# A change to a kernel

A Trainium2 kernel in Tile for eight cores. Each change is traced through the code before it is run; then its result is given, and at the end why.

## The inputs

From the reference program:

~~~python
D_MODEL = 1024
BATCH = 1
SEQ = 2048
DEPTH = 1
D_MIX = D_MODEL
D_RWKV = D_MIX // 2
D_CONV = D_MIX - D_RWKV
HEAD_SIZE = 64
N_RWKV_HEADS = D_RWKV // HEAD_SIZE
CONV_GROUPS = 8
CONV_WIDTH = 3
D_DECAY_LORA = 64
D_AAA_LORA = 64
D_GATE_LORA = 160
D_FF = -(-(8 * D_MODEL) // (3 * 256)) * 256
D_SHIFTED = 3 * D_RWKV + D_DECAY_LORA + D_AAA_LORA + D_GATE_LORA
D_IN = D_SHIFTED + 3 * D_CONV
LOG_DECAY_SCALE = 0.606531
RMS_EPS = 1e-6
GN_EPS = 64e-5
NORM_EPS = 1e-12
kernel_name = "hybrid_rwkv7_shortconv_encoder_block"
_drawn_inputs = setup_float32
def setup_float32(seed: int = 0) -> dict:
    key = jax.random.key(0)
    ks = jax.random.split(key, 32)
    def nrm(k, shape, scale):
        return jax.random.normal(k, shape, jnp.float32) * scale
    L = DEPTH
    return {
        "x": nrm(ks[0], (BATCH, SEQ, D_MODEL), 1.0),
        "norm1_w": 1.0 + nrm(ks[1], (L, D_MODEL), 0.02),
        "w_in": nrm(ks[2], (L, D_MODEL, D_IN), D_MODEL ** -0.5),
        "mu_shift": jax.random.uniform(ks[3], (L, D_SHIFTED), jnp.float32),
        "w_up_f": nrm(ks[4], (L, D_DECAY_LORA, D_RWKV), D_DECAY_LORA ** -0.5),
        "w0_f": nrm(ks[5], (L, D_RWKV), 1.0),
        "w_up_b": nrm(ks[6], (L, D_DECAY_LORA, D_RWKV), D_DECAY_LORA ** -0.5),
        "w0_b": nrm(ks[7], (L, D_RWKV), 1.0),
        "a_up_f": nrm(ks[8], (L, D_AAA_LORA, D_RWKV), D_AAA_LORA ** -0.5),
        "a0_f": nrm(ks[9], (L, D_RWKV), 0.5),
        "a_up_b": nrm(ks[10], (L, D_AAA_LORA, D_RWKV), D_AAA_LORA ** -0.5),
        "a0_b": nrm(ks[11], (L, D_RWKV), 0.5),
        "g_up": nrm(ks[12], (L, D_GATE_LORA, D_RWKV), D_GATE_LORA ** -0.5),
        "k_k": 0.85 + nrm(ks[13], (L, D_RWKV), 0.05),
        "k_a_f": 1.0 + nrm(ks[14], (L, D_RWKV), 0.05),
        "k_a_b": 1.0 + nrm(ks[15], (L, D_RWKV), 0.05),
        "r_k_f": nrm(ks[16], (L, N_RWKV_HEADS, HEAD_SIZE), 0.1),
        "r_k_b": nrm(ks[17], (L, N_RWKV_HEADS, HEAD_SIZE), 0.1),
        "gn_w": 1.0 + nrm(ks[18], (L, D_RWKV), 0.02),
        "gn_b": nrm(ks[19], (L, D_RWKV), 0.02),
        "conv_w": nrm(ks[20], (L, CONV_WIDTH, D_CONV), CONV_WIDTH ** -0.5),
        "w_out": nrm(ks[21], (L, D_MIX, D_MODEL), D_MIX ** -0.5),
        "norm2_w": 1.0 + nrm(ks[22], (L, D_MODEL), 0.02),
        "w_gate": nrm(ks[23], (L, D_MODEL, D_FF), D_MODEL ** -0.5),
        "w_up": nrm(ks[24], (L, D_MODEL, D_FF), D_MODEL ** -0.5),
        "w_down": nrm(ks[25], (L, D_FF, D_MODEL), D_FF ** -0.5),
        "norm_f_w": 1.0 + nrm(ks[26], (D_MODEL,), 0.02),
    }
def setup_float32(seed=0):
    import zlib
    import numpy as np
    out = dict(_drawn_inputs(seed))
    spreads = {}
    factors = {'k_k': 8.0,
     'k_a_f': 4.787,
     'k_a_b': 4.63,
     'gn_w': 8.0,
     'gn_b': 8.0,
     'norm2_w': 4.629,
     'norm_f_w': 2.801}
    for name, (base, spread) in spreads.items():
        noise = np.random.default_rng([zlib.crc32(name.encode()), seed]).standard_normal(out[name].shape)
        drawn = base * np.exp(spread * noise) if base else spread * noise
        out[name] = __import__('jax').numpy.asarray(drawn.astype(out[name].dtype))
    for name, factor in factors.items():
        out[name] = (out[name] * factor).astype(out[name].dtype)
    return out
def setup_inputs():
    return {k: jnp.asarray(v).astype(jnp.bfloat16) for k, v in setup_float32(0).items()}
~~~

## The kernel

This version passes the check below. Parts that the changes do not touch are left out, as marked.

~~~python
from concourse import mybir
from concourse.libnrt import PhysicalAddress, get_dma_mask_from_physical, logical_to_physical_core_id
import concourse.bass as bass
import concourse.tile as tile
BF = mybir.dt.bfloat16
F32 = mybir.dt.float32
AF = mybir.ActivationFunctionType
ALU = mybir.AluOpType
HC = 0.606531 / 2
GROUPS = [list(range(8))]
NS, NM, NQ = 22, 8, 11
def input_shard_spec():
    return {}
def kernel(tc, ins, outs):
    nc = tc.nc
    V, S, G, T = nc.vector, nc.scalar, nc.gpsimd, nc.tensor
    out_d = outs[0]
    ins = {k: v[tuple(slice(None) for _ in v.shape)] for k, v in ins.items()}
    def d2(name):
        ap = ins[name]
        return ap[0] if len(ap.shape) == 3 else ap
    persist = tc.alloc_tile_pool(name="persist", bufs=1)
    consts = persist
    left = "left"
    psum = tc.alloc_tile_pool(name="psum", bufs=1, space=bass.MemoryType.PSUM)
    def psj(name, shape=(128, 512), dt=F32):
        return psum.tile(list(shape), dt, name=name, tag="pj", bufs=2)
    def psy(name, shape=(128, 512), dt=F32):
        return psum.tile(list(shape), dt, name=name, tag="py", bufs=2)
    def psw(name, shape=(128, 512), dt=F32):
        return psum.tile(list(shape), dt, name=name, tag="pw", bufs=4)
    win_pool = tc.alloc_tile_pool(name="winp", bufs=1, side="right")
    wkv = tc.alloc_tile_pool(name="wkv", bufs=1)
    def P(name, shape, dt=BF):
        return persist.tile(list(shape), dt, name=name)
    def W(name, shape, dt=BF):
        n = 1
        for q in shape[1:]:
            n *= q
        n *= 2 if dt == BF else 4
        if n == 1024:
            return wkv.tile(list(shape), dt, name=name, tag='q', bufs=NQ)
        if n == 2048:
            return wkv.tile(list(shape), dt, name=name, tag="s", bufs=NS)
        if n == 4096:
            return wkv.tile(list(shape), dt, name=name, tag="m", bufs=NM)
        return wkv.tile(list(shape), dt, name=name)
    def WT(name, tag, bufs, shape, dt=BF):
        return wkv.tile(list(shape), dt, name=name, tag=tag, bufs=bufs)
# ... lines 50 to 56 left out
    wkv.tile([128, 512], BF, name="qfirst", tag="q", bufs=NQ)
# ... lines 58 to 77 left out
    def prow_load(eng, g, key, n, src, width=128):
        cols[key] = 64 * g + nrow[g]
        eng.dma_start(prow[g][nrow[g]:nrow[g] + n, 0:width], src)
        nrow[g] += n
    def vec(name):
        ap = ins[name]
        if name.startswith("r_k"):
            return ap[0].rearrange("h k -> (h k)")
        return ap[0] if len(ap.shape) == 2 else ap
    rows = lambda name: vec(name).rearrange("(r c) -> r c", c=128)
    mu = vec("mu_shift")
# ... lines 89 to 94 left out
    wkv_ = win_pool.tile([128, 2, 8, 516], BF, name="win_kv", tag="kv", bufs=1)
    def load_win(key, a, b):
        if key in "kv":
            t = wkv_[:, "kv".index(key), :, 0:512]
        else:
            t = win[key]
        nc.sync.dma_start(t[:], w_in[:, :, a:b])
        win[key] = t
    for key_, n_ in (("gc", 512), ("hh", 512), ("r", 512), ("gb", 512), ("lora", 288)):
        win[key_] = win_pool.tile([128, 8, n_], BF, name="win_" + key_, tag="w" + key_, bufs=1)
# ... lines 105 to 131 left out
    def asel(out, in_, pattern, base, cm, op, fill=0.0):
        G.affine_select(out=out, in_=in_, pattern=pattern, base=base, channel_multiplier=cm,
                        compare_op=op, fill=fill)
    ident = P("ident", [128, 128])
    asel(ident[:], ones[:], [[-1, 128]], 0, 1, ALU.is_equal)
    mtab = W("mtab", [2, 8], F32)
    G.memset(mtab[:], 1.0)
    asel(mtab[:], mtab[:], [[1, 8]], 0, -7, ALU.not_equal)
    mhalf = P("mhalf", [128, 4], F32)
    G.memset(mhalf[:], -0.5)
    epsg = P("epsg", [128, 1], F32)
    V.memset(epsg[:], 64e-5)
    epsr = P("epsr", [128, 1], F32)
    V.memset(epsr[:], 1e-6)
    tiny = P("tiny", [128, 1], F32)
    V.memset(tiny[:], 1e-30)
    def rms_rstd(out, ss, tmp, n):
        G.tensor_scalar(tmp, ss, 1.0 / 1024, 1e-6, ALU.mult, ALU.add)
        G.tensor_tensor(out, tmp, mhalf[0:tmp.shape[0], 0:n], ALU.pow)
    pid_v = V.partition_id()
    mask = W("mask", [2, 1], F32)
    V.tensor_copy(mask[:], mtab[:, bass.ds(pid_v, 1)])
    arsd = W("arsd", [128, 1], F32)
    S.activation(arsd[:], epsr[:], AF.Abs_reciprocal_sqrt)
    junk = W("junk", [128, 1024])
    junk_v = W("junk_v", [128, 1024])
# ... lines 158 to 162 left out
    rs1 = W("rs1", [128, 4], F32)
    rs_i = S.activation(rs1[:, 0:2], ss[:, 0:2], AF.Abs_reciprocal_sqrt, bias=epsr[:], scale=1.0 / 1024)
    with tc.issue_after(rs_i.ins):
        S.activation(junk[0:2], xh[:], AF.Square, accum_out=ss2h[0:2, 0:1])
    S.activation(rs1[0:2, 2:3], ss2h[0:2, 0:1], AF.Abs_reciprocal_sqrt, bias=epsr[0:2], scale=1.0 / 1024)
    xn = W("xn", [128, 2, 1024])
    V.tensor_scalar(xn[:, 0, :], x_sb[:, 0, :], rs1[:, 0:1], None, ALU.mult)
    xn_i = V.tensor_scalar(xn[:, 1, :], x_sb[:, 1, :], rs1[:, 1:2], None, ALU.mult)
    xhn = W("xhn", [2, 1024])
    pwarm = psy("pwarm", [128, 4, 128])
    def warm():
        T.matmul(pwarm[:], lhsT=ones[:], rhs=ones[:].unsqueeze(1).to_broadcast([128, 4, 128]), start=True, stop=True)
# ... lines 175 to 177 left out
    def cv_load(g):
        pcv = psj("pcv", [128, 64], BF)
        T.transpose(pcv[:], prow[g][:], ident[0:64, 0:64])
        V.tensor_copy(cv[:, 64 * g:64 * g + 64], pcv[:])
    def col(key, i=0):
        c = cols[key] + i
        return cv[:, c:c + 1]
    ia = tc.issue_after(xn_i.ins)
    ia.__enter__()
# ... lines 187 to 197 left out
    for kt in range(8):
        pt = psw("pt", [128, 256], BF)
        for t in range(2):
            r = T.transpose(pt[:, t * 128:(t + 1) * 128], xn[:, t, kt * 128:(kt + 1) * 128], ident[:])
        if kt % 2 == 0:
            V.tensor_scalar(hT[:, kt, 1:257], pt[:], col("norm1_w", kt), None, ALU.mult)
        else:
            ha = S.activation(hT[:, kt, 1:257], pt[:], AF.Copy, scale=col("norm1_w", kt))
            if kt % 4 == 3:
                with tc.issue_after(r.ins):
# ... lines 208 to 211 left out
    for kt in range(8):
        T.transpose(pth[:, kt, :], xhn[:, kt * 128:(kt + 1) * 128], ident[0:2, 0:2])
    c0 = cols["norm1_w"]
    V.tensor_tensor(hT[:, :, 0:258:257], pth[:], cv[:, c0:c0 + 8].unsqueeze(2).to_broadcast([128, 8, 2]), ALU.mult)
    bd = {1: ident}
    def blockones(b):
        t = W(f"bd{b}", [128, 128]) if b < 64 else P("bd64", [128, 128])
        asel(t[:], ones[:], [[-b, 128 // b], [0, b]], 0, 1, ALU.is_ge)
        asel(t[:], t[:], [[b, 128 // b], [0, b]], b - 1, -1, ALU.is_ge)
        bd[b] = t
# ... lines 222 to 229 left out
    cmat = W("cmat", [128, 128])
    V.scalar_tensor_tensor(cmat[:], bd[64][:], -1.0 / 64, ident[:], ALU.mult, ALU.add)
    j64 = P("j64", [128, 128])
    V.tensor_scalar(j64[:], bd[64][:], 1.0 / 64, None, ALU.mult)
    ia.__exit__(None, None, None)
    def proj(key, i, n=128, alloc=psj):
        ps = alloc("pj")
        for kt in range(8):
            T.matmul(ps[0:n, 0:258], lhsT=win[key][:, kt, i * 128:i * 128 + n], rhs=hT[:, kt, :],
                     start=(kt == 0), stop=(kt == 7))
        return ps
    pmt = [W(f"pmt{i}", [128, 256], F32) for i in range(3)]
    pmi = [0]
    def shifted(key, i, mi, out, n=128, eng=None, alloc=psj):
        ps = proj(key, i, n, alloc)
        pm = pmt[pmi[0] % 3]
        pmi[0] += 1
        if eng is None:
            S.activation(pm[0:n, :], ps[0:n, 1:257], AF.Copy, scale=nmu[0:n, mi:mi + 1])
        else:
            eng.tensor_scalar(pm[0:n, :], ps[0:n, 1:257], nmu[0:n, mi:mi + 1], None, ALU.mult)
        V.scalar_tensor_tensor(pm[0:n, :], ps[0:n, 0:256], hmu[0:n, mi:mi + 1], pm[0:n, :], ALU.mult, ALU.add)
        V.scalar_tensor_tensor(out, ps[0:n, 2:258], hmu[0:n, mi:mi + 1], pm[0:n, :], ALU.mult, ALU.add)
    sds = {}
    def shifted1(key, i, mi, out, eng=None):
        if i == 0:
            sds[key] = WT("sd_" + key, "sd", 2, [128, 4, 258])
        ps = proj(key, i)
        if eng is not None:
            eng.tensor_scalar(out[:, i, :], ps[:, 1:257], nmu[:, mi + i:mi + i + 1], None, ALU.mult)
            eng.tensor_scalar(sds[key][:, i, :], ps[:, 0:258], hmu[:, mi + i:mi + i + 1], None, ALU.mult)
            return
        S.activation(out[:, i, :], ps[:, 1:257], AF.Copy, scale=nmu[:, mi + i:mi + i + 1])
        S.activation(sds[key][:, i, :], ps[:, 0:258], AF.Copy, scale=hmu[:, mi + i:mi + i + 1])
    def shift_adds(out, key):
        sd = sds[key]
        V.tensor_tensor(out[:], out[:], sd[:, :, 0:256], ALU.add)
        V.tensor_tensor(out[:], out[:], sd[:, :, 2:258], ALU.add)
# ... lines 268 to 278 left out
    PT = [W(f"PT{d}", [128, 4, 4]) for d in range(2)]
# ... lines 280 to 283 left out
    def kproj(i):
        shifted("k", i, 4 + i, kT[:, i, :], alloc=(psj, psw)[i % 2])
        V.tensor_scalar(kkr[:, i, :], kT[:, i, :], col("k_k", i), None, ALU.mult)
        V.tensor_tensor(ksq[:, i, :], kkr[:, i, :], kkr[:, i, :], ALU.mult)
    def f_pa(d):
        for j in range(2):
            pa = psy("pa", [128, 2, 256])
            for a in range(2):
                hp = 2 * j + a
                T.matmul(pa[:, a, :], lhsT=aup[:, d, hp * 128:(hp + 1) * 128], rhs=lx[:], start=True, stop=True)
            S.activation(ta[d][:, 2 * j:2 * j + 2, :], pa[:], AF.Tanh, scale=0.5)
    aa = [W(f"aa{d}", [128, 4, 256]) for d in range(2)]
    def f_aa(d):
        V.tensor_scalar(aa[d][:], ta[d][:], 0.5, 0.5, ALU.mult, ALU.add)
        V.tensor_tensor(aa[d][:], aa[d][:], Pin[d][:], ALU.mult)
    def f_pw(d):
        for t in range(2):
            pw_ = psw("pw_")
            T.matmul(pw_[:], lhsT=txw[:, t * 128:(t + 1) * 128], rhs=wup[:, d, :], start=True, stop=True)
            S.activation(th[d][:, t, :], pw_[:], AF.Tanh, scale=0.5)
    last_pc = []
    def f_pc(d):
        for j in range(2):
            trid = tri["Ui" if d == 0 else "Di"]
            pc = psw("pc", [128, 2, 2, 128])
            for a in range(2):
                hp = 2 * j + a
                for t in range(2):
                    T.matmul(pc[:, a, t, :], lhsT=th[d][:, t, hp * 128:(hp + 1) * 128], rhs=trid[:], start=True, stop=False)
                    last_pc.append(T.matmul(pc[:, a, t, :], lhsT=ones[:], rhs=trid[:], start=False, stop=True))
            o = lambda q: q[:, 2 * j:2 * j + 2, :].rearrange("p a (t s) -> p a t s", t=2)
            S.activation(o(Pt[d]), pc[:], AF.Exp, scale=-HC)
# ... lines 316 to 343 left out
    for j in range(2):
        hs = slice(2 * j, 2 * j + 2)
        pss = psj("pss", [128, 2, 256])
        for a in range(2):
            for t in range(2):
                lastp = T.matmul(pss[:, a, t * 128:(t + 1) * 128], lhsT=nbb[:, t, 2 * j + a, :],
                         rhs=ident[:], start=True, stop=True)
        V.tensor_tensor(kk[:, hs, :], pss[:], kkr[:, hs, :], ALU.mult)
    f_pc(1)
# ... lines 353 to 355 left out
    def compact(out, blk):
        V.tensor_copy(out[0:64], blk[0:64, 0:64])
        V.tensor_copy(out[64:128], blk[64:128, 64:128])
# ... lines 359 to 365 left out
    cI = W("cI", [128, 64])
    compact(cI, ident)
    mK, mB, mL = [], [], []
    for d, (s_, i_, l_) in enumerate((("Us", "Ui", "Ds"), ("Ds", "Di", "Us"))):
# ... lines 370 to 390 left out
    hb_of = lambda hb: slice(hb * 64, hb * 64 + 64)
    hidx = lambda hb, hp: 2 * hp + hb
    D2 = range(2)
    ts_ = lambda t: slice(t * 8, t * 8 + 8)
    bc = lambda m: m[:].unsqueeze(1).to_broadcast([128, 8, 64])
    AR = [W(f"ar{d}", [128, 4, 2, 256]) for d in D2]
    bt = [W(f"bt{d}", [128, 4, 256]) for d in D2]
    NL = [W(f"nl{d}", [128, 16, 64]) for d in D2]
    Q = [W(f"q{d}", [128, 16, 64]) for d in D2]
    X = [W(f"xx{d}", [128, 16, 64]) for d in D2]
# ... lines 401 to 404 left out
    for d in D2:
# ... lines 406 to 410 left out
        for which in (1, 0):
            for hb in range(2):
# ... lines 413 to 420 left out
                if which == 0:
                    S.activation(dst, pg[:], AF.Copy, scale=-1.0)
                else:
                    V.tensor_tensor(dst, pg[:], nlev1[("Us", "Ds")[d]][:].unsqueeze(1).unsqueeze(1).to_broadcast([128, 2, 4, 64]), ALU.mult)
# ... lines 425 to 428 left out
    for d in D2:
        for t in range(2):
            pxt = psy("pxt", [128, 8, 64])
            for j in range(8):
                for cb in range(2):
                    T.matmul(pxt[hb_of(cb), j, :], lhsT=Q[d][hb_of(cb), t * 8 + j, :], rhs=cI[hb_of(cb), :], start=True, stop=True)
            S.activation(X[d][:, ts_(t), :], pxt[:], AF.Copy)
    kt_ = [WT(f"kt{d}", f"kt{d}", 1, [128, 4, 256]) for d in D2]
    RHS = [W(f"rhs{d}", [128, 16, 128]) for d in D2]
    Ktk = [W(f"ktk{d}", [128, 2, 512]) for d in D2]
    BA = [W(f"ba{d}", [128, 16, 128]) for d in D2]
    NK = [W(f"nk{d}", [128, 16, 128]) for d in D2]
    vc = W("vc", [128, 2, 512])
    oT = P("oT", [128, 8, 256])
    xg = WT("xg", "xg", 1, [128, 2, 256])
    ia = tc.issue_after(last.ins)
# ... lines 445 to 452 left out
    def f_kd(d):
        for hp in range(4):
            V.tensor_scalar(kd[d][:, hp, :], ta[d][:, hp, :], hka[:, 4 * d + hp:4 * d + hp + 1],
                            oka[:, 4 * d + hp:4 * d + hp + 1], ALU.mult, ALU.add)
        V.tensor_tensor(kd[d][:], kd[d][:], kT[:], ALU.mult)
        V.tensor_tensor(kt_[d][:], kd[d][:], Pin[d][:], ALU.mult)
        V.tensor_tensor(AR[d][:, :, 1, :], rT[:], Pt[d][:], ALU.mult)
    def f_nk(d, t, hb):
        u0 = t * 8 + hb * 4
        pg = psy("pg", [128, 4, 128])
        for hp in range(4):
            for cb in range(2):
                c = 2 * t + cb
                T.matmul(pg[hb_of(cb), hp, :], lhsT=kt_[d][hb_of(hb), hp, c * 64:(c + 1) * 64],
                         rhs=AR[d][hb_of(hb), hp, :, c * 64:(c + 1) * 64], start=True, stop=True)
        V.tensor_tensor(NK[d][:, u0:u0 + 4, :], pg[:], mK[d][:].unsqueeze(1).to_broadcast([128, 4, 128]), ALU.mult)
    def f_ba(d, hb):
        pg = psy("pgb", [128, 2, 4, 64])
        for t in range(2):
            for hp in range(4):
                for cb in range(2):
                    c = 2 * t + cb
                    T.matmul(pg[hb_of(cb), t, hp, :], lhsT=bt[d][hb_of(hb), hp, c * 64:(c + 1) * 64],
                             rhs=AR[d][hb_of(hb), hp, 1, c * 64:(c + 1) * 64], start=True, stop=True)
        V.tensor_tensor(BA[d][:].rearrange("p (t b h) c -> p t b h c", t=2, b=2)[:, :, hb, :, 64:128], pg[:],
                        mB[d][:, 64:128].unsqueeze(1).unsqueeze(1).to_broadcast([128, 2, 4, 64]), ALU.mult)
    def f_vc(t):
        pv = psy("pv")
        for i in range(4):
            T.matmul(pv[:, i * 128:(i + 1) * 128], lhsT=vT[:, i, t * 128:(t + 1) * 128], rhs=cmat[:], start=True, stop=True)
        S.activation(vc[:, t, :], pv[:], AF.Copy)
    def f_tr(d, t):
        pA = psy("pA", [128, 1024], BF)
        for hp in range(4):
            T.transpose(pA[:, hp * 128:(hp + 1) * 128], AR[d][:, hp, 0, t * 128:(t + 1) * 128], ident[:])
            T.transpose(pA[:, 512 + hp * 128:512 + (hp + 1) * 128], kt_[d][:, hp, t * 128:(t + 1) * 128], ident[:])
        rv = RHS[d][:, t * 8:(t + 1) * 8, :].rearrange("p (b h) c -> p h b c", b=2)
        V.tensor_copy(rv[:, :, :, 0:64], pA[:, 0:512].rearrange("p (h b c) -> p h b c", h=4, b=2))
        S.activation(Ktk[d][:, t, :], pA[:, 512:1024], AF.Copy)
    def f_trb(d, t):
        pB = psy("pB", [128, 512], BF)
        for hp in range(4):
            T.transpose(pB[:, hp * 128:(hp + 1) * 128], bt[d][:, hp, t * 128:(t + 1) * 128], ident[:])
        S.activation(BA[d][:, t * 8:(t + 1) * 8, 0:64].rearrange("p (b h) c -> p h b c", b=2),
                     pB[:].rearrange("p (h b c) -> p h b c", h=4, b=2), AF.Copy, scale=-1.0)
    def f_nv(d, t):
        pn = psy("pn", [128, 8, 64])
        for hb in range(2):
            for hp in range(4):
                u = t * 8 + hb * 4 + hp
                h = hidx(hb, hp)
                for cb in range(2):
                    T.matmul(pn[hb_of(cb), hb * 4 + hp, :], lhsT=NK[d][hb_of(cb), u, 0:64],
                             rhs=vc[hb_of(cb), t, h * 64:(h + 1) * 64], start=True, stop=True)
        S.activation(RHS[d][:, t * 8:(t + 1) * 8, 64:128], pn[:], AF.Copy)
    cvs = {}
    def f_gc(i):
        pgc = proj("gc", i)
        cvs[i] = WT(f"gc{i}", "gc", 2, [128, 258])
        S.activation(cvs[i][:], pgc[:, 0:258], AF.Copy)
    def f_hh(i):
        phh = proj("hh", i)
        uu = WT(f"uu{i}", "uu", 2, [128, 258])
        V.tensor_tensor(uu[:], phh[:, 0:258], cvs[i][:], ALU.mult)
        cvt = WT(f"cvt{i}", "cvt", 2, [128, 256], F32)
        S.activation(cvt[:], uu[:, 0:256], AF.Copy, scale=col("conv", i))
        V.scalar_tensor_tensor(cvt[:], uu[:, 1:257], col("conv", 4 + i), cvt[:], ALU.mult, ALU.add)
        V.scalar_tensor_tensor(cvt[:], uu[:, 2:258], col("conv", 8 + i), cvt[:], ALU.mult, ALU.add)
        cvs[i] = cvt
    def f_gb(i):
        pgb = proj("gb", i)
        V.tensor_tensor(oT[:, 4 + i, :], pgb[:, 1:257], cvs[i][:], ALU.mult)
    def f_xg(q):
        n = (128, 32)[q]
        shifted("lora", 1 + q, 13 + q, xg[0:n, q, :], n=n)
        S.activation(sg[0:n, q, :], xg[0:n, q, :], AF.Tanh, scale=0.5)
        V.tensor_scalar(sg[0:n, q, :], sg[0:n, q, :], 0.5, 0.5, ALU.mult, ALU.add)
    def shift_adds_after(out, key):
        with tc.issue_after(last.ins):
            shift_adds(out, key)
    def conv(i):
        f_gc(i)
        f_hh(i)
        f_gb(i)
    ee, e2, gs, gw, zz = (W("late" + q, [128, 4, 256]) for q in ("ee", "e2", "gs", "gw", "zz"))
    def f_ee():
        for hp in range(4):
            V.tensor_scalar(ee[:, hp, :], kd[0][:, hp, :], col("r_k_f", hp), None, ALU.mult)
            V.tensor_scalar(e2[:, hp, :], kd[1][:, hp, :], col("r_k_b", hp), None, ALU.mult)
        V.tensor_tensor(ee[:], ee[:], e2[:], ALU.add)
        V.tensor_tensor(ee[:], ee[:], rT[:], ALU.mult)
    def f_gs(j):
        hs = slice(2 * j, 2 * j + 2)
        pgu = psj("pgu", [128, 2, 256])
        for a in range(2):
            hp = 2 * j + a
            T.matmul(pgu[:, a, :], lhsT=gup[:, 0, hp * 128:(hp + 1) * 128], rhs=sg[:, 0, :], start=True, stop=False)
            T.matmul(pgu[:, a, :], lhsT=gup[0:32, 1, hp * 128:(hp + 1) * 128], rhs=sg[0:32, 1, :], start=False, stop=True)
        S.activation(gs[:, hs, :], pgu[:], AF.Copy)
        for a in range(2):
            S.activation(gw[:, 2 * j + a, :], pgu[:, a, :], AF.Copy, scale=col("gn_w", 2 * j + a))
    def f_zz(j):
        hs = slice(2 * j, 2 * j + 2)
        pbo = psj("pbo", [128, 2, 256])
        T.matmul(pbo[:], lhsT=bd[64][:], rhs=ee[:, hs, :], start=True, stop=True)
        V.tensor_tensor(zz[:, hs, :], pbo[:], vT[:, hs, :], ALU.mult)
        for hp in (2 * j, 2 * j + 1):
            G.tensor_scalar(zz[:, hp, :], zz[:, hp, :], col("gn_b", hp), None, ALU.add)
        G.tensor_tensor(zz[:, hs, :], zz[:, hs, :], gs[:, hs, :], ALU.mult)
    dense = [(shifted1, "v", i, 8, vT) for i in range(4)]
    dense += [(f_xg, 0), (f_xg, 1)]
# ... lines 564 to 573 left out
    slots = [0]
    def fill(last=False):
        k = slots[0]
        slots[0] += 1
        for lst, tot, k0, n in ((dense, 8, 0, 36), (light, 35, 4, 35)):
            want = tot - (0 if last else max(0, tot - max(0, k + 1 - k0) * tot // n))
            while lst and tot - len(lst) < want:
                f = lst.pop(0)
                f[0](*f[1:])
    def half(ap, b, which):
        return ap.rearrange("p u (n w b) -> p u n w b", w=2, b=b)[:, :, :, which, :]
    streams = [(d, t) for d in D2 for t in range(2)]
    for b in (2, 4, 8, 16, 32):
        LL = WT("lb", "ly", 4, [128, 2, 16, 64])
        YY = WT("yy", "ly", 4, [128, 2, 16, 64])
        L = [LL[:, d] for d in D2]
        yy_ = [YY[:, d] for d in D2]
        for d, t in streams:
# ... lines 592 to 594 left out
            for j in range(8):
                for cb in range(2):
                    T.matmul(py[hb_of(cb), j, :], lhsT=L[d][hb_of(cb), t * 8 + j, :], rhs=Q[d][hb_of(cb), t * 8 + j, :], start=True, stop=True)
            S.activation(yy_[d][:, u, :], py[:], AF.Copy)
            fill()
        for d, t in streams:
# ... lines 601 to 609 left out
            if b < 32:
                px = psw("px", [128, 8, 32])
                if b < 4:
                    T.matmul(px[:], lhsT=ident[:], rhs=xh_, start=True, stop=False)
                for j in range(8):
                    for cb in range(2):
# ... lines 616 to 618 left out
                if b < 4:
                    S.activation(xh_, pxv, AF.Copy)
                else:
                    V.tensor_tensor(xh_, pxv, xh_, ALU.add)
            fill()
    fill(True)
    WU = [WT(f"wu{d}", "ly", 4, [128, 16, 128]) for d in D2]
    def f_wu(d, q):
        wu = WU[d]
        pw = psw("pwu", [128, 4, 128])
        for j in range(4):
            u = q * 4 + j
            for cb in range(2):
                T.matmul(pw[hb_of(cb), j, :], lhsT=Q[d][hb_of(cb), u, :], rhs=RHS[d][hb_of(cb), u, :], start=True, stop=True)
        if q % 2 == 0:
            S.activation(wu[:, q * 4:q * 4 + 4, :], pw[:], AF.Copy)
        else:
            V.tensor_copy(wu[:, q * 4:q * 4 + 4, :], pw[:])
# ... lines 637 to 639 left out
    MG = [WT(f"mg{d}", "ly", 4, [128, 4, 4, 128]) for d in D2]
    PTF = W("ptf", [128, 4, 4], F32)
# ... lines 642 to 649 left out
    XS = [{}, {}]
    for d in D2:
        with tc.issue_after(g0.ins):
            G.tensor_copy(pack[:, d, 512:516], PT[d][:, :, 3 if d == 0 else 0])
    def maps(j):
        for d in D2:
            c = j if d == 0 else 3 - j
            t, cb = c // 2, c % 2
            pm_ = psj("pm_", [128, 4, 128])
            for hp, hb in per:
                u = t * 8 + hb * 4 + hp
                o = 0 if j > 0 else 64
                T.matmul(pm_[hb_of(hb), hp, o:128], lhsT=WU[d][hb_of(cb), u, 0:64], rhs=BA[d][hb_of(cb), u, o:128], start=True, stop=True)
            if j > 0:
                V.tensor_tensor(MG[d][:, c, :, 0:64], pm_[:, :, 0:64], cI[:].unsqueeze(1).to_broadcast([128, 4, 64]), ALU.add)
            S.activation(MG[d][:, c, :, 64:128], pm_[:, :, 64:128], AF.Copy)
            G.tensor_tensor(MG[d][:, c, :, 64:128], MG[d][:, c, :, 64:128], AR[d][:, :, 1, c * 64:(c + 1) * 64], ALU.add)
    PXX = [{}, {}]
    def local(j):
        for d in D2:
            c = j if d == 0 else 3 - j
            t, cb = c // 2, c % 2
            pxx = (psy, psw)[d]("pxx", [128, 4, 128] if j < 3 else [128, 2, 4, 64])
            PXX[d][j] = pxx
            if j == 0:
                T.matmul(pxx[:, :, 0:64], lhsT=ident[:], rhs=cI[:].unsqueeze(1).to_broadcast([128, 4, 64]), start=True, stop=False)
            for hp, hb in per:
                u = t * 8 + hb * 4 + hp
                hs = slice(hidx(hb, hp) * 64, hidx(hb, hp) * 64 + 64)
                pv = pxx[hb_of(hb), hp, 64:128] if j < 3 else pxx[hb_of(hb), 1, hp, :]
                T.matmul(pv, lhsT=Ktk[d][hb_of(cb), t, hs], rhs=vc[hb_of(cb), t, hs], start=(j > 0 and hp == 0), stop=False)
                if j == 0:
                    T.matmul(pxx[hb_of(hb), hp, :], lhsT=BA[d][hb_of(cb), u, 0:64], rhs=WU[d][hb_of(cb), u, :], start=False, stop=(hp == 3))
                else:
                    T.matmul(pv, lhsT=BA[d][hb_of(cb), u, 0:64], rhs=WU[d][hb_of(cb), u, 64:128], start=False, stop=False)
    def chain(j):
        for d in range(2):
            c = j if d == 0 else 3 - j
            XS[d][c] = cur[d]
            t, cb = c // 2, c % 2
            pxx = PXX[d][j]
            if j < 3:
                if j > 0:
                    for hp in range(4):
                        for hb in range(2):
                            for q in range(2):
                                T.matmul(pxx[hb_of(hb), hp, q * 64:q * 64 + 64], lhsT=MG[d][hb_of(hb), c, hp, 0:64],
                                         rhs=cur[d][hb_of(hb), hp, q * 64:q * 64 + 64], start=False, stop=(hp == 3 and q == 1))
                nxt = W(f"xs{d}{j}", [128, 4, 128])
                n = 4 if d == 0 else 2
                V.tensor_tensor(nxt[:, 0:n], pxx[:, 0:n], PT[d][:, 0:n, c].unsqueeze(2).to_broadcast([128, n, 128]), ALU.mult)
                for hp in range(n, 4):
                    S.activation(nxt[:, hp], pxx[:, hp], AF.Copy, scale=PTF[:, hp, c:c + 1])
                cur[d] = nxt
            else:
                for hp in range(4):
                    for hb in range(2):
                        T.matmul(pxx[hb_of(hb), 1, hp, :], lhsT=MG[d][hb_of(hb), c, hp, 0:64],
                                 rhs=cur[d][hb_of(hb), hp, 64:128], start=False, stop=False)
                        T.matmul(pxx[hb_of(hb), 0, hp, :], lhsT=cur[d][hb_of(hb), hp, 0:64],
                                 rhs=MG[d][hb_of(hb), c, hp, 0:64], start=False, stop=(hp == 3))
                if d == 0:
                    S.activation(pack[:, d, 0:512], pxx[:].rearrange("p a b c -> p (a b c)"), AF.Copy)
                else:
                    V.tensor_copy(pack[:, d, 256:512], pxx[:, 1].rearrange("p b c -> p (b c)"))
                    S.activation(pack[:, d, 0:256], pxx[:, 0].rearrange("p b c -> p (b c)"), AF.Copy)
    local(0)
    maps(0)
    local(1)
    maps(1)
    for d, q in ((0, 2), (0, 3), (1, 0), (1, 1)):
        f_wu(d, q)
    for j in range(4):
        chain(j)
        if j < 2:
            local(j + 2)
            maps(j + 2)
    every = win_pool.tile([128, 8, 1032], BF, name="every", tag="kv", bufs=1)
    with tc.collective(replica_groups=GROUPS, shared_outs=[every[:]], sems=1) as cc:
        (recv,) = cc.sems
        inc = cc.remote_dma_broadcast_einops(every[:], pack[:].rearrange("p a b -> p (a b)"), remote_sem=recv, repeat="R p f -> S p R f")
        cc.wait_inc(recv, inc, acquire=[every[:]])
    HT = [W(f"ht{d}", [128, 2, 4, 2, 64]) for d in D2]
    YA = [W(f"ya{d}", [128, 2, 4, 2, 64]) for d in D2]
    yb = {}
    def y_local(d, cb):
        py_ = psy("py_", [128, 2, 4, 64])
        for t in range(2):
            for hp, hb in per:
                u = t * 8 + hb * 4 + hp
                h = hidx(hb, hp)
                T.matmul(py_[hb_of(hb), t, hp, :], lhsT=vc[hb_of(cb), t, h * 64:(h + 1) * 64], rhs=NK[d][hb_of(cb), u, 64:128], start=True, stop=False)
                r = T.matmul(py_[hb_of(hb), t, hp, :], lhsT=WU[d][hb_of(cb), u, 64:128], rhs=BA[d][hb_of(cb), u, 64:128], start=False, stop=True)
        S.activation(YA[d][:].rearrange("p t h b s -> p b t h s")[:, cb], py_[:], AF.Copy)
        return r
    def h_map(d, t):
        ph = psw("ph", [128, 4, 2, 64])
        for hp in range(4):
            for cb in range(2):
                for hb in range(2):
                    r = T.matmul(ph[hb_of(hb), hp, cb, :], lhsT=XS[d][2 * t + cb][hb_of(hb), hp, 0:64], rhs=MG[d][hb_of(hb), 2 * t + cb, hp, 64:128],
                                 start=True, stop=True)
        S.activation(HT[d][:, t], ph[:], AF.Copy)
        return r
    def y_head(t):
        y_ = yb[t] = psy("yb", [128, 4, 2, 64])
        T.matmul(y_[:], lhsT=ident[:], rhs=YA[0][:, t], start=True, stop=False)
        return T.matmul(y_[:], lhsT=ident[:], rhs=YA[1][:, t], start=False, stop=False)
    def y_chunk(t, d, cb):
        c = 2 * t + cb
        for hp in range(4):
            for hb in range(2):
                r = T.matmul(yb[t][hb_of(hb), hp, cb, :], lhsT=XS[d][c][hb_of(hb), hp, 64:128], rhs=MG[d][hb_of(hb), c, hp, 64:128],
                             start=False, stop=False)
        return r
    conv(2)
    y_local(0, 0)
    conv(3)
    y_local(0, 1)
    for t in range(2):
        h_map(0, t)
    for cb in range(2):
        y_local(1, cb)
    for t in range(2):
        h_map(1, t)
    fillers = []
    for t in range(2):
        fillers += [(y_head, t)] + [(y_chunk, t, d, cb) for d in D2 for cb in range(2) if 2 * t + cb != (0 if d == 0 else 3)]
    spre = [win_pool.tile([128, 8, 4, 64], BF, name="spre0", tag="wlora", bufs=1), spre1]
    G.memset(spre[0][:, 0], 0.0)
    G.memset(spre[1][:, 7], 0.0)
    ev = every[:].rearrange("p r (d f) -> p r d f", d=2)
    ev_m = [ev[:, :, d, 0:256].rearrange("p r (h k) -> p r h k", h=4) for d in D2]
    ev_b = [ev[:, :, d, 256:512].rearrange("p r (h k) -> p r h k", h=4) for d in D2]
    ms = [W(f"ms{d}", [128, 8, 4, 64]) for d in D2]
    def decay_maps(eng, a, b):
        for d in D2:
            lo, hi = (a, b) if d == 0 else (8 - b, 8 - a)
            o = -1 if d == 0 else 1
            eng.tensor_tensor(ms[d][:, lo:hi], ev_m[d][:, lo:hi],
                            ev[:, lo + o:hi + o, d, 512:516].unsqueeze(3).to_broadcast([128, b - a, 4, 64]), ALU.mult)
    decay_maps(V, 1, 2)
    G.tensor_copy(pp[:, 1:9, :, :], ev[:, :, :, 512:516])
    for j in range(2, 6):
        decay_maps(G, j, j + 1)
    for d in D2:
        for hp in range(4):
            S.activation(ms[d][:, 6 - 5 * d, hp, :], ev_m[d][:, 6 - 5 * d, hp, :], AF.Copy, scale=pp[:, 6 - 3 * d, d, hp:hp + 1])
    pfill = psj("pfill")
    lastpf = None
    for j in range(1, 7):
        for d in range(2):
            src = j if d == 0 else 7 - j
            dst = src + (1 if d == 0 else -1)
            xi = ev_b[d][:, src - dst + src] if j == 1 else spre[d][:, src]
            pf = psw("pf", [128, 4, 64])
            for hp in range(4):
                for hb in range(2):
                    lhsT = ms[d][hb_of(hb), src, hp, :]
                    if lastpf is None or hp + hb > 0:
                        r = T.matmul(pf[hb_of(hb), hp, :], lhsT=lhsT, rhs=xi[hb_of(hb), hp, :], start=True, stop=True)
                    else:
                        with tc.issue_after(lastpf.ins):
                            r = T.matmul(pf[hb_of(hb), hp, :], lhsT=lhsT, rhs=xi[hb_of(hb), hp, :], start=True, stop=True)
            lastpf = r
            V.tensor_tensor(spre[d][:, dst], pf[:], ev_b[d][:, src], ALU.add)
            if fillers:
                with tc.issue_after(lastpf.ins):
                    f = fillers.pop(0)
                    lastpf = f[0](*f[1:])
            elif j < 6:
                with tc.issue_after(lastpf.ins):
                    lastpf = T.matmul(pfill[:, 0:256], lhsT=ident[:], rhs=ev[:, 0, 0, 0:256], start=True, stop=True)
    S.activation(spre[0][:, 1], ev_b[0][:, 0], AF.Copy)
    S.activation(spre[1][:, 6], ev_b[1][:, 7], AF.Copy)
    S.activation(arsd[:], HT[1][:, 1, 0, 0, 0:1], AF.Abs_reciprocal_sqrt)
    xin = W("xin", [128, 8, 64])
    for d in D2:
        V.tensor_tensor(xin[:, 4 * d:4 * d + 4, :], spre[d][:, bass.ds(pid_v, 1), :, :].rearrange("p o a b -> p (o a) b"),
                        pp[:, bass.ds(pid_v + 2 * d, 1), d, :].rearrange("p o a -> p (o a)").unsqueeze(2).to_broadcast([128, 4, 64]), ALU.mult)
    win_pool.release()
    wg_d = d2("w_gate").rearrange("(k p) c -> p k c", p=128)
    wu_d = d2("w_up").rearrange("(k p) c -> p k c", p=128)
    fa = tc.alloc_tile_pool(name="fa", bufs=1, side="right", reuse_waits="tile")
    gu3 = fa.tile([128, 2, 8, 516], BF, name="gu3", tag="kv", bufs=1)
    gu4 = fa.tile([128, 2, 8, 512], BF, name="gu4", tag="gchh", bufs=1)
    woutb = fa.tile([128, 4, 1024], BF, name="woutb", tag="r", bufs=1)
    wo_d = d2("w_out").rearrange("(k p) c -> p k c", p=128)
    lastd = [nc.sync.dma_start(woutb[:], wo_d[:, 4:8, :])]
    def dma_next(dst, src):
        with tc.issue_after(lastd[0].ins):
            lastd[0] = nc.sync.dma_start(dst, src)
    pos = {}
    def po_conv(t, half_, ns=(0, 1, 2, 3)):
        if 0 in ns:
            pos[t, half_] = psw("po")
        po = pos[t, half_]
        for n in ns:
            r = T.matmul(po[:], lhsT=oT[:, 4 + n, t * 128:(t + 1) * 128], rhs=woutb[:, n, half_ * 512:half_ * 512 + 512], start=(n == 0), stop=False)
        return r
    with tc.issue_after(lastpf.ins):
        lastpo = po_conv(0, 0)
    with tc.issue_after(lastpo.ins):
        for d in D2:
            for t in range(2):
                for hp in range(4):
                    for hb in range(2):
                        lasty = T.matmul(yb[t][hb_of(hb), hp, :, :], lhsT=xin[hb_of(hb), 4 * d + hp, :], rhs=HT[d][hb_of(hb), t, hp, :, :],
                                         start=False, stop=(d == 1 and hp == 3))
    gnmm = [None]
    gsq = [W(f"gnysq{q}", [128, 4, 128]) for q in range(2)]
    def group_norm(t, after):
        tsl = slice(t * 128, t * 128 + 128)
        ybv = yb[t][:].rearrange("p h b s -> p h (b s)")
        rsy, tmp = (W(f"gn{q}{t}", [128, 4, 128])[:] for q in ("rsy", "tmp"))
        if t == 0:
            for q in range(2):
                S.activation(gsq[q][:], yb[q][:].rearrange("p h b s -> p h (b s)"), AF.Square)
        ysq = gsq[t][:]
        V.tensor_tensor(tmp, ybv, gw[:, :, tsl], ALU.mult)
        pvar = psj("pvar", [128, 4, 128])
        with tc.issue_after(after.ins):
            gnmm[0] = T.matmul(pvar[:], lhsT=j64[:], rhs=ysq, start=True, stop=True)
        S.activation(rsy, pvar[:], AF.Abs_reciprocal_sqrt, bias=epsg[:])
        V.tensor_tensor(tmp, tmp, rsy, ALU.mult)
        V.tensor_tensor(oT[:, 0:4, tsl], tmp, zz[:, :, tsl], ALU.add)
    with tc.issue_after(lasty.ins):
        lastpo = po_conv(0, 1, (0, 1))
    group_norm(0, lastpo)
    with tc.issue_after(gnmm[0].ins):
        lastpo = po_conv(0, 1, (2, 3))
    group_norm(1, lastpo)
    with tc.issue_after(gnmm[0].ins):
        lastpo = po_conv(1, 0, (0, 1))
    wkv.release()
    fb = tc.alloc_tile_pool(name="fb", bufs=1, reuse_waits="tile")
    gu5 = fa.tile([128, 2, 8, 256], BF, name="gu5", tag="gb", bufs=1)
    wdn = [fb.tile([128, 2, 1024], BF, name=f"wdn{f}") for f in range(10)]
    wdn.append(fa.tile([128, 2, 1152], BF, name="wdn10", tag="lora", bufs=1))
    x2w = fb.tile([128, 1024], F32, name="x2w")
    junk2 = fb.tile([128, 1024], BF, name="junk2")
    wf = fb.tile([128, 1024], BF, name="wf")
    actTs = [fb.tile([128, 22, 128], BF, name=f"actT{t}") for t in range(2)]
    x2 = fb.tile([128, 2, 1024], F32, name="x2")
    fb.tile([128, 2, 128], BF, name="sl_", tag="sl", bufs=2)
    wouta = fb.tile([128, 4, 1024], BF, name="wouta", tag="wouta", bufs=1)
    arsd2 = fb.tile([128, 1], F32, name="arsd2")
    one2 = fb.tile([128, 1], F32, name="one2")
    V.memset(one2[:], 1.0)
    fins = [fb.tile([128, 1024], BF, name=f"fin{t}") for t in range(2)]
    xn2s = [fb.tile([128, 1024], BF, name=f"xn2{t}") for t in range(2)]
    h2T = [fb.tile([128, 8, 128], BF, name=f"h2T{t}") for t in range(2)]
    gu = [fb.tile([128, 2, 8, 512], BF, name=f"gu{f}") for f in range(3)] + [gu3, gu4, gu5]
    for f in (-1, 4, 5, 0, 1, 2, 3):
        if f < 0:
            dma_next(wouta[:], wo_d[:, 0:4, :])
            continue
        n = min(512, 2816 - f * 512)
        dma_next(gu[f][:, 0, :, 0:n], wg_d[:, :, f * 512:f * 512 + n])
        dma_next(gu[f][:, 1, :, 0:n], wu_d[:, :, f * 512:f * 512 + n])
    wdn_d = d2("w_down").rearrange("(k p) c -> p k c", p=128)
    for f in range(11):
        dma_next(wdn[f][:, :, 0:1024], wdn_d[:, 2 * f:2 * f + 2, :])
    dma_next(wf[:], ins["norm_f_w"].rearrange("(o f) -> o f", o=1).to_broadcast([128, 1024]))
    ss2 = fb.tile([128, 2, 16], F32, name="ss2")
    def sumsq_part(t, hs, c):
        S.activation(junk2[:, hs], x2[:, t, hs], AF.Square, accum_out=ss2[:, t, c:c + 1])
    def sumsq(t, h, c):
        S.activation(junk2[:, h * 512:(h + 1) * 512], x2[:, t, h * 512:(h + 1) * 512], AF.Square, accum_out=ss2[:, t, c + h:c + h + 1])
    def rstd_act(t, c):
        G.tensor_scalar(ss2[:, t, c + 2:c + 3], ss2[:, t, c:c + 1], 1.0 / 1024, 1e-6, ALU.mult, ALU.add)
        S.activation(ss2[:, t, c + 3:c + 4], ss2[:, t, c + 1:c + 2], AF.Abs_reciprocal_sqrt, bias=ss2[:, t, c + 2:c + 3], scale=1.0 / 1024)
        return ss2[:, t, c + 3:c + 4]
    def rstd_pool(t, c):
        G.tensor_tensor(ss2[:, t, c:c + 1], ss2[:, t, c:c + 1], ss2[:, t, c + 1:c + 2], ALU.add)
        rms_rstd(ss2[:, t, c + 3:c + 4], ss2[:, t, c:c + 1], ss2[:, t, c + 2:c + 3], 1)
        return ss2[:, t, c + 3:c + 4]
    for t in range(2):
        xn2, hh2 = xn2s[t], h2T[t]
        for half_ in range(2):
            hs = slice(half_ * 512, half_ * 512 + 512)
            if t == 1 and half_ == 0:
                with tc.issue_after(lastpo.ins):
                    po_conv(1, 0, (2, 3))
                    po_conv(1, 1)
            po = pos[t, half_]
            for kt in range(4):
                with tc.issue_after(lastpo.ins):
                    lastpo = T.matmul(po[:], lhsT=oT[:, kt, t * 128:(t + 1) * 128], rhs=wouta[:, kt, hs], start=False, stop=(kt == 3))
            if t == 0:
                V.tensor_tensor(x2[:, t, hs], po[:], x_sb[:, t, hs], ALU.add)
                sumsq(t, half_, 0)
            else:
                with tc.issue_after(hv.ins):
                    V.tensor_tensor(x2[:, t, hs], po[:], x_sb[:, t, hs], ALU.add)
                with tc.issue_after(ha.ins):
                    sumsq(t, half_, 0)
        rstd = rstd_act(t, 0) if t == 0 else rstd_pool(t, 0)
        V.tensor_scalar(xn2[:, 0:576], x2[:, t, 0:576], rstd, None, ALU.mult)
        S.activation(xn2[:, 576:1024], x2[:, t, 576:1024], AF.Copy, scale=rstd)
        for q in range(2):
            pt2 = psy("pt2", [128, 4, 128], BF)
            for k in range(4):
                T.transpose(pt2[:, k, :], xn2[:, (4 * q + k) * 128:(4 * q + k + 1) * 128], ident[:])
            for k in range(4):
                kt = 4 * q + k
                if q == 0:
                    hv = V.tensor_scalar(hh2[:, kt, :], pt2[:, k, :], col("norm2_w", kt), None, ALU.mult)
                else:
                    ha = S.activation(hh2[:, kt, :], pt2[:, k, :], AF.Copy, scale=col("norm2_w", kt))
        if t == 0:
            with tc.issue_after(ha.ins):
# ... lines 962 to 964 left out
    for t in range(2):
        actT = actTs[t]
        for g in (8, 9, 10, 0, 1, 2, 3, 4, 5, 6, 7):
# ... lines 968 to 974 left out
            sl = fb.tile([128, 2, 128], BF, name="sl", bufs=2)
            S.activation(sl[:], pgt[:, 0], AF.Silu)
            V.tensor_tensor(actT[:, 2 * g:2 * g + 2, :], pgt[:, 1], sl[:], ALU.mult)
    for t in range(2):
        actT = actTs[t]
        fin = fins[t]
        if t == 1:
            S.activation(arsd2[:], sl[:, 0, 0:1], AF.Abs_reciprocal_sqrt, bias=one2[:], scale=0.0)
        parts = ((0, 512), (512, 1024)) if t == 0 else ((0, 512), (512, 896), (896, 1024))
        for q, (a, b) in enumerate(parts):
# ... lines 985 to 993 left out
        else:
            V.tensor_tensor(ss2[:, t, 11:12], ss2[:, t, 8:9], ss2[:, t, 9:10], ALU.add)
            V.tensor_scalar(ss2[:, t, 12:13], ss2[:, t, 11:12], 1.0 / 1024, 1e-6, ALU.mult, ALU.add)
            S.activation(ss2[:, t, 13:14], ss2[:, t, 10:11], AF.Abs_reciprocal_sqrt, bias=ss2[:, t, 12:13], scale=1.0 / 1024)
            rstd = ss2[:, t, 13:14]
        if t == 0:
            G.tensor_scalar(fin[:], x2w[:], rstd, None, ALU.mult)
        else:
            V.tensor_scalar(fin[:, 0:512], x2w[:, 0:512], rstd, None, ALU.mult)
            S.activation(fin[:, 512:1024], x2w[:, 512:1024], AF.Copy, scale=rstd)
        if t == 0:
            gas = [fa.tile([128, 8, 512], BF, name="ga0", tag="r", bufs=1), fb.tile([128, 8, 512], BF, name="gb0", tag="wouta", bufs=1)]
        else:
            gas = [fa.tile([128, 8, 512], BF, name="ga1", tag="kv", bufs=1), fa.tile([128, 8, 512], BF, name="gb1", tag="gchh", bufs=1)]
# ... lines 1008 to 1035 left out
~~~

## The check

Each version is built for the chip and then run in the instruction-level simulator with its race detector on. The run must end, and the outputs must be finite and agree with the reference within bounds. A version can fail by a data race, a semaphore race, a deadlock, NaN or inf, wrong values, a read of memory that it has not written, or a refusal by the build. The simulator fills memory that was never written with NaN and refuses most reads of bytes that still belong to an earlier tile. Tile gives a tile its slot at its first write; tiles of one tag take their slots in the order in which the code first writes them, while other ready work may be reordered; a deadlock over slots is found when the kernel is built.

## Change 1, to the kernel above

~~~diff
--- before.py
+++ after.py
@@ -730,18 +730,17 @@
         inc = cc.remote_dma_broadcast_einops(every[:], pack[:].rearrange("p a b -> p (a b)"), remote_sem=recv, repeat="R p f -> S p R f")
         cc.wait_inc(recv, inc, acquire=[every[:]])
     HT = [W(f"ht{d}", [128, 2, 4, 2, 64]) for d in D2]
-    YA = [W(f"ya{d}", [128, 2, 4, 2, 64]) for d in D2]
     yb = {}
     def y_local(d, cb):
-        py_ = psy("py_", [128, 2, 4, 64])
         for t in range(2):
+            if t not in yb:
+                yb[t] = psy("yb", [128, 4, 2, 64])
             for hp, hb in per:
                 u = t * 8 + hb * 4 + hp
                 h = hidx(hb, hp)
-                T.matmul(py_[hb_of(hb), t, hp, :], lhsT=vc[hb_of(cb), t, h * 64:(h + 1) * 64], rhs=NK[d][hb_of(cb), u, 64:128], start=True, stop=False)
-                r = T.matmul(py_[hb_of(hb), t, hp, :], lhsT=WU[d][hb_of(cb), u, 64:128], rhs=BA[d][hb_of(cb), u, 64:128], start=False, stop=True)
-        S.activation(YA[d][:].rearrange("p t h b s -> p b t h s")[:, cb], py_[:], AF.Copy)
-        return r
+                T.matmul(yb[t][hb_of(hb), hp, cb, :], lhsT=vc[hb_of(cb), t, h * 64:(h + 1) * 64], rhs=NK[d][hb_of(cb), u, 64:128],
+                         start=(d == 0 and cb == 0 and hp == 0), stop=False)
+                T.matmul(yb[t][hb_of(hb), hp, cb, :], lhsT=WU[d][hb_of(cb), u, 64:128], rhs=BA[d][hb_of(cb), u, 64:128], start=False, stop=False)
     def h_map(d, t):
         ph = psw("ph", [128, 4, 2, 64])
         for hp in range(4):
@@ -751,10 +750,6 @@
                                  start=True, stop=True)
         S.activation(HT[d][:, t], ph[:], AF.Copy)
         return r
-    def y_head(t):
-        y_ = yb[t] = psy("yb", [128, 4, 2, 64])
-        T.matmul(y_[:], lhsT=ident[:], rhs=YA[0][:, t], start=True, stop=False)
-        return T.matmul(y_[:], lhsT=ident[:], rhs=YA[1][:, t], start=False, stop=False)
     def y_chunk(t, d, cb):
         c = 2 * t + cb
         for hp in range(4):
@@ -774,7 +769,7 @@
         h_map(1, t)
     fillers = []
     for t in range(2):
-        fillers += [(y_head, t)] + [(y_chunk, t, d, cb) for d in D2 for cb in range(2) if 2 * t + cb != (0 if d == 0 else 3)]
+        fillers += [(y_chunk, t, d, cb) for d in D2 for cb in range(2) if 2 * t + cb != (0 if d == 0 else 3)]
     spre = [win_pool.tile([128, 8, 4, 64], BF, name="spre0", tag="wlora", bufs=1), spre1]
     G.memset(spre[0][:, 0], 0.0)
     G.memset(spre[1][:, 7], 0.0)
@@ -870,9 +865,10 @@
         pvar = psj("pvar", [128, 4, 128])
         with tc.issue_after(after.ins):
             gnmm[0] = T.matmul(pvar[:], lhsT=j64[:], rhs=ysq, start=True, stop=True)
-        S.activation(rsy, pvar[:], AF.Abs_reciprocal_sqrt, bias=epsg[:])
-        V.tensor_tensor(tmp, tmp, rsy, ALU.mult)
-        V.tensor_tensor(oT[:, 0:4, tsl], tmp, zz[:, :, tsl], ALU.add)
+        for a, b in ((0, 2), (2, 4)) if t == 0 else ((0, 4),):
+            S.activation(rsy[:, a:b], pvar[:, a:b], AF.Abs_reciprocal_sqrt, bias=epsg[:])
+            V.tensor_tensor(tmp[:, a:b], tmp[:, a:b], rsy[:, a:b], ALU.mult)
+            V.tensor_tensor(oT[:, a:b, tsl], tmp[:, a:b], zz[:, a:b, tsl], ALU.add)
     with tc.issue_after(lasty.ins):
         lastpo = po_conv(0, 1, (0, 1))
     group_norm(0, lastpo)
~~~

### Trace

1. The hunks in order.
   - `y_local` loses `py_` (tag "py") and the `YA` tiles. It writes `yb[t]` (tag "py", 2 slots) at `[hb_of(hb), hp, cb, :]`, with `start` only at d=0, cb=0, hp=0, and loses its return value.
   - `y_head` and its identity matmuls go, and `fillers` loses two entries.
   - `group_norm` for t=0 runs its ACT/V/V tail on head pairs 0:2 and 2:4.

2. Does the new layout hold the same sums? Before, `py_[t, hp]` was copied into `YA[d]` at t, hp, cb, and `y_head` added `YA[0]` and `YA[1]` into `yb[t][hp, cb]`. Now both d go straight to `yb[t][.., hp, cb, :]`. Each output is 64 partitions by 64 columns, and each operand pair starts at partition 64·cb on both sides. The indices agree, and one bf16 rounding disappears.

3. Are the written bits right? For t=0, d=0, cb=0, hp=0, hb=0, the `vc`/`NK` matmul has `start=True`. It clears the bank over partitions 0–63 and writes columns 0–63. The `WU`/`BA` matmul adds there. For hb=1 the same happens on partitions 64–127, and the clear stays in those two quadrants.
   - At hp=1, cb=0 (columns 128–191) the bits are clear, so the first matmul overwrites and the second adds.
   - At cb=1, hp=3 (columns 448–511) the bits are still clear, so it overwrites and then adds. With d=1 everything adds.
   - This needs hp=0 first for each hb. The order of `per` is left out. `local(1)` uses `start=(j > 0 and hp == 0)` over the same list and needs the same order to be right. The suspicion closes with that line, together with the bank-wide clear the Trainium skill's PSUM page describes.

4. Who closes the group? The last matmul has `stop=(d == 1 and hp == 3)` for each t and hb, and `gsq` and `tmp` read afterwards. So no stop is missing.

5. Slots of "py". Before `y_local(0, 0)` the two slots hold `PXX[0][2]` and `PXX[0][3]`. They are freed by the readers in `chain(2)` and by the ACT copy into `pack` in `chain(3)`; both precede in the code and need nothing from `yb`. `yb[0]` and `yb[1]` then fill both slots until `group_norm(0)`. Between them `conv` takes "pj", `h_map` and `pf` take "pw", and `pfill`, `pvar` take "pj". The next printed `psy` is `pt2`, after both group norms. No cycle forms. SBUF use does not grow.

6. Fillers. For t=0 the chunks are (0,1), (1,0), (1,1); for t=1 they are (0,0), (0,1), (1,0). That makes six, popped at j=1,2,3. At j=4,5 the `elif` runs `pfill`. Every `XS[d][c]` used was set by `chain`. `lastpf` is set on each trip, and at j=6 it holds the `pf` matmul. No removed return value has a printed user.

7. `group_norm`. For t=0 the pairs are 0:2 and 2:4; for t=1, the single 0:4. `rsy` and `tmp` are views that slice along dim 1. Each piece of `tmp` is multiplied after its own `rsy`, and `oT[:, 0:2, tsl]` and `oT[:, 2:4, tsl]` cover 0:4. Each V instruction has SBUF inputs starting at partition 0, so none differ in quadrant. Only ACT reads `pvar`. This closes.

8. Which rows of the array write each `yb` bank? In `y_local` the contraction lies on `hb_of(cb)`: rows 0–63 for cb=0, rows 64–127 for cb=1. The output lies on `hb_of(hb)` for both hb. Before, one `py_` tile belonged to one cb, so each bank saw one row tile. Now `yb[0]`, partitions 0–63, is written from rows 0–63 by `y_local(d, 0)` and from rows 64–127 by `y_local(d, 1)`. The PSUM page of the Trainium skill says that two TensorE writes from different row tiles into one bank × quadrant at the same time collide, with software left to keep them apart.

9. What separates them? For d=0, `conv(3)` lies between in the code, with full 128-row matmuls. For d=1, `for cb in range(2): y_local(1, cb)` has nothing between. `y_local(1, 0)` issues 16 matmuls to `yb[0]` and 16 to `yb[1]`, all from rows 0–63; then `y_local(1, 1)` starts on `yb[0]` from rows 64–127. No instruction of another engine stands between, because the ACT copy of `py_` and the change of slot went with the removed block. All these writers are on TensorE, so Tile gives them queue order only, and its stated protection excludes row tiles.

10. Does distance close it? The last row-0 write of `yb[0]` is 16 matmuls before the first row-64 write, and the TensorE page says matmuls complete in program order. A real overlap in time is therefore doubtful. Still, no wait orders the pair, and a detector that works from ordering rather than timing would report it.

11. Does the older code mix row tiles the same way? `PXX[0][1]` takes rows 64–127 in `local(1)` and rows 0–63 for hb=0 in `chain(1)`. `chain(1)`, however, reads `MG[0][:, 1]`, which V, ACT and G make from the `maps(1)` matmuls issued after `local(1)`, so a semaphore separates the two. `f_ba(d, hb)` keeps one hb per bank. `f_nv`, `h_map` and `y_chunk` pair row tile with equal column tile, so their quadrants differ. The bare switch in `y_local(1, 0)` → `y_local(1, 1)` is new.

12. `y_local(1, 1)` writes hb=0 from rows 64–127, and `y_chunk` later writes hb=0 from rows 0–63. `h_map(1, t)` and the `pf` matmuls lie between, and the latter wait for the collective's data, so this later switch is ordered.

13. Weighing. Values, written bits, slots and `group_norm` close. The open place is the row-tile switch within `yb[0]` and `yb[1]` with no wait. It exists on every schedule that keeps code order, though whether the pair counts as simultaneous is less sure. The forecast is a PSUM conflict between TensorE writes of different row tiles. If it passes, in-order matmul completion and the 16-matmul distance are what carry it.

Verdict before the run: it fails with a data race (chance of passing: 42 in 100).

### Result

The version failed with a data race.

~~~text
concourse.bass_interp.WorkerRaceCondition: Worker process crashed during simulation: 1 (exit code 1), 2 (exit code 1), 3 (exit code 1), 4 (exit code 1), 5 (exit code 1), 6 (exit code 1), 7 (exit code 1), 8 (exit code 1)
Worker 1 raised bass_rust.PsumBankConflict: PSUM bank conflict (core 0): PE WRITE(yb_2931) and the earlier PE WRITE(yb_2931) both use PSUM bank 1, partitions 0-31, and nothing orders them: the earlier instruction is PE instruction #4148 and engine PE is only synchronized with PE instructions through #4088. PSUM collision: two Tensor Engine matmuls from different row tiles (stationary operands at SBUF partitions 64 and 0, tiling mode 64x64) write the same PSUM bank quadrant (partitions 0-63 and 0-63) without ordering. The PE array runs different row tiles of one tiling mode concurrently; on trn [cut]
Prior Instruction I-3014 :  PE Matmult out=[dt.float32@yb_2931_set+448:[[512, 64], [1, 64]]] in=[dt.bfloat16@ba0_879_set+131520:[[2048, 64], [1, 64]], dt.bfloat16@wu0_2445_set+131520:[[2048, 64], [1, 64]]] start_tensor_calc=False stop_tensor_calc=False tile_size=(64, 64) tile_position=(64, 0) ldweights=False  layer=timed_kernel
Current Instruction I-3069 :  PE Matmult out=[dt.float32@yb_2931_set:[[512, 64], [1, 64]]] in=[dt.bfloat16@nk1_882_set+64:[[2048, 64], [1, 64]], dt.bfloat16@vc_883_set:[[1024, 64], [1, 64]]] start_tensor_calc=False stop_tensor_calc=False tile_size=(64, 64) tile_position=(0, 0) ldweights=False  layer=timed_kernel
Prior Instruction Traceback:
File "kernel.py", line 763, in kernel
y_local(0, 1)
File "kernel.py", line 743, in y_local
T.matmul(yb[t][hb_of(hb), hp, cb, :], lhsT=WU[d][hb_of(cb), u, 64:128], rhs=BA[d][hb_of(cb), u, 64:128], start=False, stop=False)
~~~

## Trying a fix

Step 8 named the row-tile mix, but the message reports another switch than step 9 did. The prior write, #4148, is the `WU`/`BA` matmul of `y_local(0, 1)` at column 448 (hp=3, cb=1), rows 64–127. The current one is the first `vc`/`NK` matmul of `y_local(1, 0)`, rows 0–63. Both write partitions 0–63 of one `yb` tile; only `h_map(0, t)` lies between, and PE is synchronized through #4088. Removing the per-cb `py_` tiles set it off; the same slip recurs at `y_local(1, 0)` → `y_local(1, 1)`. A repair needs a PE wait at each switch, or an explicit drain. Grouping calls by cb leaves one local switch, across `conv(3)`, where `f_gb` takes the "pj" slot that the ACT copy in `f_gc` frees. The message's tail is cut.

~~~diff
--- before.py
+++ after.py
@@ -760,10 +760,10 @@
     conv(2)
     y_local(0, 0)
+    y_local(1, 0)
     conv(3)
     y_local(0, 1)
+    y_local(1, 1)
     for t in range(2):
         h_map(0, t)
-    for cb in range(2):
-        y_local(1, cb)
     for t in range(2):
         h_map(1, t)
~~~

Both cb=0 calls precede the `gc` matmuls of `conv(3)`, whose ACT reader the `gb` matmuls wait for, so the cb=1 calls follow a covering wait. All four calls then precede every `h_map`, and the first `pf` waits for a "pw" slot freed by an `h_map` reader, which covers the switch to `y_chunk`. Starts and slots stay as they were. The risk is the scheduler moving cb=1 matmuls ahead of the waiting `gb` matmuls; code order makes that unlikely. Chance of passing: 80 in 100.

The patched version passed the check.

The run confirms that grouping the calls by cb leaves no unordered row-tile pair that the detector reports; it does not show which wait covers each switch, and the patched version was not run on a chip. In the cause, "only `h_map(0, t)` lies between" is false: the t=1 matmuls of `y_local(0, 1)` do too. The patch cures the fault. It gives up running `h_map(0, t)` before the d=1 sums. "A repair needs a PE wait at each switch", or an explicit drain there, holds only while both row tiles write one bank: a `py_` tile per cb, as in the first kernel, also avoids these switches, but brings back the copies into `YA`. A longer-lived tile per cb would still meet the switch to `y_chunk`.

## Why change 1 failed

The rule, in the message and on the Trainium skill's PSUM page: two matmuls from different row tiles of one tiling mode must not write one bank × quadrant at the same time, and software must order them. In the first kernel each `py_` tile had one cb, hence one row tile, and `y_head` added from `YA` with 128-row matmuls.

Chip: the page measured collisions for overlapping row tiles. Here the t=1 and `h_map` matmuls lie between and matmuls complete in program order, so actual harm is unclear.

The trace in hindsight. Steps 8 and 9 decided it: row tile follows cb, and only queue order remains.

Step 9 names the wrong first pair. It checks d=0 as "`conv(3)` lies between" and passes over `y_local(0, 1)` → `y_local(1, 0)`, the pair reported. Step 11's "The bare switch in `y_local(1, 0)` → `y_local(1, 1)` is new" has the same gap; that pair was not reached by the failing run.

Step 12 is false in its reason, "the latter wait for the collective's data, so this later switch is ordered". `pack` is written from `chain(3)` and never reads `yb`, so that wait does not prove `y_local(1, 1)` done. The patched version puts every `h_map` after the four calls, so the slot that the first `pf` takes can supply that proof; step 12's own order was not run that far.

Settled: distance does not satisfy the detector. The switch across `conv(3)` is accepted, since the patched version keeps it and passes. The order of `per` is not printed: step 3 inferred it from `local(1)`, and the right values of the patched version agree with it.

To carry over. When partial sums are moved into one longer-lived PSUM tile, list, across calls too, every pair of its writers that share a bank × quadrant and come from different row tiles of one tiling mode, and find the wait that proves the earlier matmul finished.
